# A change to a kernel

A Trainium2 kernel in Tile. Each change is traced through the code before it is run; then its result is given, and at the end why.

## The inputs

From the reference program:

~~~python
D_MODEL = 1024
BATCH = 1
SEQ = 1024
DEPTH = 1
HEAD_DIM = 64
N_Q_HEADS = 8
N_KV_HEADS = 2
Q_REP = N_Q_HEADS // N_KV_HEADS
ATTN_WIDTH = N_Q_HEADS * HEAD_DIM
KV_WIDTH = N_KV_HEADS * HEAD_DIM
WINDOW = 128
ATTN_BLOCK = 128
N_GMLP_GROUPS = 8
GMLP_WIDTH = D_MODEL - ATTN_WIDTH
GMLP_GROUP_DIM = GMLP_WIDTH // N_GMLP_GROUPS
CHUNK = 128
MIX_WIDTH = ATTN_WIDTH + GMLP_WIDTH
IN_WIDTH = ATTN_WIDTH + 2 * KV_WIDTH + 2 * GMLP_WIDTH
N_EXPERTS = 32
TOP_K = 4
D_FF = D_MODEL
SWIGLU_LIMIT = 7.0
SWIGLU_ALPHA = 1.702
MOE_BLOCK = 128
LN_EPS = 1e-5
DEEPNORM_ALPHA = (2.0 * DEPTH) ** 0.25
DEEPNORM_BETA = (8.0 * DEPTH) ** -0.25
NEG_INF = -1e30
kernel_name = "hybrid_swa_sink_gmlp_moe_deepnorm"
~~~

The reference program's inputs, by name, type and shape:

~~~text
x: float32 [1, 1024, 1024]
w_in: float32 [1, 1024, 1792]
b_in: float32 [1, 1792]
sinks: float32 [1, 8]
ln_v_g: float32 [1, 512]
ln_v_b: float32 [1, 512]
w_spatial: float32 [1, 8, 128, 128]
b_spatial: float32 [1, 8, 128]
w_out: float32 [1, 1024, 1024]
b_out: float32 [1, 1024]
ln1_g: float32 [1, 1024]
ln1_b: float32 [1, 1024]
w_router: float32 [1, 1024, 32]
b_router: float32 [1, 32]
w_gate: float32 [1, 32, 1024, 1024]
b_gate: float32 [1, 32, 1024]
w_up: float32 [1, 32, 1024, 1024]
b_up: float32 [1, 32, 1024]
w_down: float32 [1, 32, 1024, 1024]
b_down: float32 [1, 32, 1024]
ln2_g: float32 [1, 1024]
ln2_b: float32 [1, 1024]
~~~

## The kernel

This version passes the check below. Parts that the changes do not touch are left out, as marked.

~~~python
import math
from contextlib import ExitStack
import concourse.bass as bass
import concourse.tile as tile
from concourse import mybir
from concourse._compat import with_exitstack
F32 = mybir.dt.float32
F32R = mybir.dt.float32r
F16 = mybir.dt.float16
I32 = mybir.dt.int32
AF = mybir.ActivationFunctionType
OP = mybir.AluOpType
AX = mybir.AxisListType
PSUM = bass.MemoryType.PSUM
DRAM = bass.MemoryType.DRAM
S, D, NB = 1024, 1024, 8
ALPHA = 2.0 ** 0.25
EPS = 1e-5
NEG = -1e30
SENT = -3.0e38
BIG = 3.0e38
NE = 32
LIMIT = 7.0
HS, WS, ZS = 2.0 ** 4, 2.0 ** 10, 2.0 ** 8
G2S = 2.0 ** 11
# ... lines 26 to 34 stand in the diff
CAP = [CAP[r] for r in ORDER]
NFL = NE * 12
class Layer:
    def __init__(self, tc, ctx, a):
        self.tc, self.nc, self.a = tc, tc.nc, a
        self.base = ctx.enter_context(tc.tile_pool(name="base", bufs=1))
        self.dram = ctx.enter_context(tc.tile_pool(name="dram", bufs=1, space=DRAM))
    def consts(self):
        nc, p, a = self.nc, self.base, self.a
        self.iden = p.tile([128, 128], F32, name="iden")
        self.amask = p.tile([128, 2, 128], F32, name="amask")
        ones = self.amask[:, 0]
        nc.gpsimd.memset(ones, 1.0)
        nc.gpsimd.affine_select(self.iden, ones, pattern=[[-1, 128]], compare_op=OP.is_equal, fill=0.0,
                                base=0, channel_multiplier=1)
        self.i4 = p.tile([128, 32], F32, name="i4")
        nc.gpsimd.tensor_copy(self.i4, self.iden[:, 0:32])
        for g in range(1, 4):
            nc.gpsimd.tensor_add(self.i4, self.i4, self.iden[:, 32 * g:32 * g + 32])
        self.mhalf = p.tile([128, 8], F32, name="mhalf")
        nc.gpsimd.memset(self.mhalf, -0.5)
        self.iden16 = p.tile([128, 128], F16, name="iden16")
        nc.gpsimd.tensor_copy(self.iden16, self.iden)
        self.ones16 = p.tile([128, 128], F16, name="ones16")
        nc.gpsimd.memset(self.ones16, 1.0)
        self.below = p.tile([128, 128], F16, name="below")
        nc.gpsimd.affine_select(self.below, self.ones16, pattern=[[1, 128]], compare_op=OP.is_gt, fill=0.0,
                                base=0, channel_multiplier=-1)
        self.iota1 = p.tile([128, 256], F16, name="iota1")
        nc.gpsimd.iota(self.iota1, pattern=[[1, 256]], base=1, channel_multiplier=0,
                       allow_small_or_imprecise_dtypes=True)
        self.dummy = p.tile([128, 2], F32, name="dummy")
        nc.gpsimd.iota(self.dummy[:, 0:1], pattern=[[1, 1]], base=S, channel_multiplier=1,
                       allow_small_or_imprecise_dtypes=True)
        nc.gpsimd.tensor_scalar(self.dummy[:, 1:2], self.dummy[:, 0:1], -1.0, None, op0=OP.mult)
        self.tri = p.tile([96, 32], F32, name="tri")
        self.ibd = p.tile([96, 96], F32, name="ibd")
        nc.sync.dma_start(self.ibd, a["slots"])
        for g in range(3):
            gs = slice(32 * g, 32 * g + 32)
            nc.gpsimd.affine_select(self.tri[gs], ones[gs, 0:32], pattern=[[-1, 32]], compare_op=OP.is_gt,
                                    fill=0.0, base=0, channel_multiplier=1)
        nc.gpsimd.memset(self.amask, 0.0)
        nc.gpsimd.affine_select(self.amask[:, 0], self.amask[:, 0], pattern=[[1, 128]], compare_op=OP.is_gt,
                                fill=NEG, base=0, channel_multiplier=-1)
        nc.gpsimd.affine_select(self.amask[:, 1], self.amask[:, 1], pattern=[[-1, 128]], compare_op=OP.is_ge,
                                fill=NEG, base=0, channel_multiplier=1)
        self.ecol = p.tile([32, 1], F16, name="ecol")
        nc.gpsimd.iota(self.ecol, pattern=[[1, 1]], base=0, channel_multiplier=1,
                       allow_small_or_imprecise_dtypes=True)
        self.LG = p.tile([128, NB, 36], F32, name="LG")
        nc.gpsimd.memset(self.LG, SENT)
        self.T8 = p.tile([128, NB, 8], F32, name="T8")
        nc.gpsimd.memset(self.T8, SENT)
        self.M = p.tile([128, NB, NE], F16, name="M")
        self.cum = p.tile([128, NB + 1, NE], F16, name="cum")
        nc.gpsimd.memset(self.cum[:, 0], 0.0)
        self.TS = p.tile([96, NB, 128], F16, name="TS")
        self.FH = p.tile([128, NB], F32, name="FH")
# ... lines 94 to 100 left out
    def mixer(self):
# ... lines 102 to 105 left out
        self.v = keep.tile([128, NB, 128], F32, name="v")
        self.u = keep.tile([128, 4, S], F32, name="u")
        self.g = keep.tile([128, NB, 512], F32, name="g")
        self.stages()
        with ExitStack() as right:
            def pool(n):
                return right.enter_context(tc.tile_pool(name=n, bufs=1, side="right"))
            self.pl = pool("pl")
            with ExitStack() as main:
                self.px, self.pwt = (main.enter_context(tc.tile_pool(name=n, bufs=1, side="right")) for n in ("px", "pwt"))
                raw = ExitStack()
                self.prw = raw.enter_context(tc.tile_pool(name="prw", bufs=1, side="right"))
# ... lines 118 to 120 left out
        self.pb = self.left.enter_context(tc.tile_pool(name="pb", bufs=1))
        self.blocks()
    def project(self, raw):
        tc, nc, a = self.tc, self.nc, self.a
        px, pl, pwt, prw, ps = self.px, self.pl, self.pwt, self.prw, self.ps
        nc.gpsimd.memset(self.kbd[0:64, 1], 0.0)
        nc.gpsimd.memset(self.kbd[64:128, 0], 0.0)
        ORD = ["q0", "q1", "k", "g0", "q2", "g1", "q3", "v", "u0", "u1", "u2", "u3"]
        TCOL = {"q0": 0, "q1": 1, "q2": 2, "q3": 3, "k": 4, "v": 5, "u0": 6, "u1": 7, "u2": 8, "u3": 9}
# ... lines 130 to 137 left out
        def split_w(n):
            t = RW.pop(n)
# ... lines 140 to 146 left out
            W.setdefault(units[n][0], []).append((wh, wl))
# ... lines 148 to 156 left out
        def t_mm(i):
            h = seq[i][0]
            (wh, wl), = W.pop(i)
            pt = ps.tile([128, 512], F32, name="psp", bufs=2)
# ... lines 161 to 165 left out
        def t_out(i, pt):
# ... lines 167 to 171 left out
            elif pc == "k":
                for z in range(2):
                    zs = slice(64 * z, 64 * z + 64)
                    nc.vector.tensor_scalar(self.kbd[zs, z, hs], pt[zs], self.bT[zs, c:c + 1], None, op0=OP.add)
            elif pc == "v":
                vt = pl.tile([128, 4, 128], F32, name="vt", bufs=1)
                nc.scalar.activation(vt.rearrange("p a b -> p (a b)"), pt, AF.Identity, bias=self.bT[:, c:c + 1])
                def back():
                    pv = ps.tile([128, 4, 128], F32, name="pst", bufs=2)
# ... lines 181 to 183 left out
                slots.setdefault(i + 1, []).append(back)
            else:
                nc.scalar.activation(self.u[:, c - 6, hs], pt, AF.Gelu_apprx_tanh, bias=self.bT[:, c:c + 1])
        def m_block(i, t, w):
            h, pc = seq[i]
            b, n = 4 * h + t, int(pc[1])
            pm = ps.tile([128, 512], F32, name="psp", bufs=2)
# ... lines 191 to 202 left out
        def ln1(b):
# ... lines 204 to 207 left out
            nc.vector.tensor_reduce(st[:, 0], g, axis=AX.X, op=OP.add)
            nc.vector.tensor_scalar(st[:, 1], st[:, 0], 1.0 / 64, None, op0=OP.mult)
            nc.vector.tensor_sub(g, g, bc(st[:, 1]))
            nc.scalar.activation(sq, g, AF.Square)
        def ln2(b):
            g, st, sq = LN[b]
            nc.vector.tensor_reduce(st[:, 2], sq, axis=AX.X, op=OP.add)
            nc.vector.tensor_scalar(st[:, 2], st[:, 2], 1.0 / 64, EPS, op0=OP.mult, op1=OP.add)
            nc.gpsimd.tensor_tensor(st[:, 3], st[:, 2], self.mhalf, op=OP.pow)
        def ln3(b):
            g, st, sq = LN.pop(b)
# ... lines 219 to 221 left out
        slots = {}
        def later(i, f, *x):
            slots.setdefault(i, []).append(lambda: f(*x))
        P = len(ORD)
        for h in range(2):
            i0 = P * h + ORD.index("g1") + 1
# ... lines 228 to 257 left out
        for i, (h, pc) in enumerate(seq):
# ... lines 259 to 264 left out
            else:
                w = W.pop(i)
# ... lines 267 to 284 left out
            for f in slots.pop(i, []):
# ... lines 286 to 289 left out
    def small_loads(self, pl):
# ... lines 291 to 300 left out
        for g in range(8):
            nc.gpsimd.affine_select(self.wsT[:, g], self.wsT[:, g], pattern=[[1, 128]], compare_op=OP.is_ge, fill=0.0,
                                    base=0, channel_multiplier=-1)
        nc.gpsimd.dma_start(self.bs, a["bs_rep"])
    def stages(self):
        nc, a, p, ps = self.nc, self.a, self.pk, self.ps
# ... lines 307 to 313 left out
        MX = self.MX = {}
        def blocks(b):
            return [(0, b - 1), (1, b)] if b else [(0, b)]
        def scores_mm(b, c):
            k0 = max(b - 1, 0) * 128
            nk = 256 if b else 128
            pp = PS[b, c] = ps.tile([128, 2, 256], F32, name="psc", bufs=2)
            nc.tensor.matmul(pp[:, :, :nk], self.q[:, c, 128 * b:128 * b + 128], self.kbd[:, :, k0:k0 + nk],
                             start=True, stop=True)
        def scores_max(b, c):
# ... lines 324 to 329 left out
            s, st, pp = P[b], ST[b], PS.pop((b, c))
            for z in range(2):
                i = 2 * c + z
                nc.vector.tensor_tensor_reduce(out=s[:, c, z, :nk], in0=pp[:, z, :nk], in1=m0, scale=0.125,
                                               scalar=self.sink[:, i:i + 1], op0=OP.add, op1=OP.max,
                                               accum_out=st[:, 0, i:i + 1])
        def exps(b):
            nk = 256 if b else 128
            s, st = P[b], ST[b]
            nc.vector.tensor_scalar(st[:, 1], st[:, 0], -1.0, None, op0=OP.mult)
# ... lines 340 to 344 left out
        def weigh(b):
            nk = 256 if b else 128
            s, st = P[b], ST.pop(b)
            nc.vector.tensor_add(st[:, 4], st[:, 3], st[:, 2])
            nc.vector.reciprocal(st[:, 4], st[:, 4])
            for i in range(8):
                nc.vector.tensor_scalar(s[:, i // 2, i % 2, :nk], s[:, i // 2, i % 2, :nk], st[:, 4, i:i + 1], None,
                                        op0=OP.mult)
        def turn(b):
            s = P.pop(b)
            for i, kb in blocks(b):
                for z in range(2):
                    pp = ps.tile([128, 4, 128], F32, name="pst", bufs=2)
# ... lines 358 to 365 left out
        def attend_mm(b):
            mh, ml = mixed(b)
            po = PS[b] = ps.tile([128, 4, 128], F32, name="pso", bufs=2)
            n = len(blocks(b))
            for i, kb in blocks(b):
                for z in range(2):
                    nc.tensor.matmul(po[64 * z:64 * z + 64], self.v[:, kb, 64 * z:64 * z + 64], PT.pop((b, i, z)),
                                     start=(i == 0), stop=(i == n - 1))
            nc.scalar.copy(mh[:, 0:4], po)
        def attend_ml(b):
            mh, ml = MX[b]
            nc.vector.tensor_sub(ml[:, 0:4], PS.pop(b), mh[:, 0:4].bitcast(F32))
        def gate(b):
            mh, ml = mixed(b)
            pg = ps.tile([128, 4, 128], F32, name="pso", bufs=2)
# ... lines 381 to 389 left out
        def gate_cp(b):
            mh, ml = mixed(b)
            sg = PS.pop((b, "g"))
            nc.scalar.copy(mh[:, 4:8], sg)
            nc.vector.tensor_sub(ml[:, 4:8], sg, mh[:, 4:8].bitcast(F32))
        for f in (scores_mm, scores_max, exps, gate_cp, weigh, turn, attend_mm, attend_ml, gate):
            setattr(self, f.__name__, f)
    def start_out(self):
        tc, nc, a = self.tc, self.nc, self.a
        pt = self.pt = self.left.enter_context(tc.tile_pool(name="pt", bufs=1))
        XB = self.XB = {}
        def load_xb(b):
            XB[b] = pt.tile([128, D], F32, name="xb", bufs=2)
            nc.sync.dma_start(XB[b], a["x"][b])
# ... lines 404 to 407 left out
        self.load_xb, self.wo_piece = load_xb, wo_piece
        self.wo = [wo_piece(m) for m in range(5)]
    def weights(self):
# ... lines 411 to 413 left out
        def wo_split(m):
# ... lines 415 to 418 left out
            if m < 3:
                self.wo.append(self.wo_piece(m + 5))
        for m in range(4):
            wo_split(m)
        self.turn(1)
        self.gate(1)
        self.gate_cp(1)
        for m in range(4, 8):
            wo_split(m)
            if m == 4:
                self.load_xb(0)
    def blocks(self):
        nc, a = self.nc, self.a
        pb, pt, ps = self.pb, self.pt, self.ps
        XB, MX = self.XB, self.MX
        woh, wol = self.woh, self.wol
        bout = self.row(pb, "b_out", D, nc.sync)
        l1g = self.row(pb, "ln1_g", D)
        l1b = self.row(pb, "ln1_b", D)
        brow = self.row(pb, "b_router", 32)
        wr = pb.tile([128, 8, 32], F32, name="wr")
        nc.gpsimd.dma_start(wr, a["w_r"])
        H, PO, HT, PL, TK = {}, {}, {}, {}, {}
        def xb_mul(b):
            nc.scalar.mul(XB[b], XB[b], ALPHA)
        def xb_add(b):
            nc.gpsimd.tensor_add(XB[b], XB[b], bout)
        def out_mm(b, n):
            mh, ml = MX[b]
            po = PO[b, n] = ps.tile([128, 512], F32, name="psp", bufs=2)
            for k in (4, 5, 6, 7, 0, 1, 2, 3):
                nc.tensor.matmul(po, mh[:, k], woh[n][:, k], start=(k == 4), stop=False)
                nc.tensor.matmul(po, ml[:, k], woh[n][:, k], start=False, stop=False)
                nc.tensor.matmul(po, mh[:, k], wol[n][:, k], start=False, stop=(k == 3))
        def out_add(b, n):
            x = XB[b]
            cs = slice(512 * n, 512 * n + 512)
            nc.vector.tensor_add(x[:, cs], PO.pop((b, n)), x[:, cs])
            if n == 0:
                HT[b] = pb.tile([128, 2, 6], F32, name="bn", bufs=2), pb.tile([128, 4], F32, name="mv", bufs=2)
            nc.vector.bn_stats(HT[b][0][:, n], x[:, cs])
            if n:
                self.scale1(*HT[b])
        def norm1(b):
            x = XB[b]
# ... lines 464 to 470 stand in the diff
            h = XB[b]
            hi = pt.tile([128, 2, D], F16, name="t4k", bufs=3)
            nc.scalar.activation(hi[:, 0], h, AF.Copy, scale=HS)
            nc.vector.scalar_tensor_tensor(hi[:, 1], h, HS, hi[:, 0], op0=OP.mult, op1=OP.subtract,
                                           accum_out=self.FH[:, b:b + 1])
            rows = slice(128 * b, 128 * b + 128)
            nc.sync.dma_start(self.htab[rows], hi.rearrange("p a d -> p (a d)"))
            nc.sync.dma_start(self.h32[rows], h)
            ha = pt.tile([128, D], F32, name="t4k", bufs=3)
# ... lines 480 to 486 stand in the diff
                for c in range(4):
                    k = 4 * n + c
                    nc.tensor.transpose(pp[:, c], h[:, 128 * k:128 * k + 128], self.iden)
                nc.scalar.copy(hT[:, 4 * n:4 * n + 4], pp)
        def route2(b):
            hT = H.pop(b)
            pp = PL[b] = ps.tile([128, 512], F32, name="pst", bufs=2)
            for k in range(8):
                gs = slice(32 * (k % 4), 32 * (k % 4) + 32)
                nc.tensor.matmul(pp[gs, :128], wr[:, k], hT[:, k], start=(k < 4), stop=(k >= 4),
                                 tile_position=(0, 32 * (k % 4)))
        def route2b(b):
            lp = pb.tile([128, 128], F32, name="lp", bufs=1)
            nc.vector.tensor_copy(lp, PL[b][:, :128])
            PL[b] = lp
        def route3(b):
            p2 = ps.tile([128, 512], F32, name="psc", bufs=2)
            nc.tensor.matmul(p2[:, :32], PL.pop(b), self.i4, start=True, stop=True)
            lg = self.LG[:, b, 0:NE]
            nc.vector.tensor_add(lg, p2[:, :32], brow)
            t8 = pb.tile([128, 8], F32, name="t8", bufs=2)
            nc.vector.max(t8, lg)
            gt = pb.tile([128, 44], F32, name="gt", bufs=1)
            nc.vector.tensor_scalar(gt[:, 32:33], t8[:, 0:1], -1.0, None, op0=OP.mult)
            nc.scalar.activation(gt[:, 0:32], lg, AF.Exp, bias=gt[:, 32:33])
            nc.scalar.activation(gt[:, 36:40], t8[:, 0:4], AF.Exp, bias=gt[:, 32:33], accum_out=gt[:, 33:34])
            nc.vector.tensor_copy(self.T8[:, b, 0:4], t8[:, 0:4])
            mr = pb.tile([128, 36], F32, name="mr", bufs=2)
            nc.vector.match_replace(out=mr, in_to_replace=self.T8[:, b], in_values=self.LG[:, b], imm_value=BIG)
            mk = self.M[:, b]
            nc.vector.tensor_scalar(mk, mr[:, 0:NE], 1.0e38, None, op0=OP.is_gt)
            nc.vector.tensor_add(self.cum[:, b + 1], self.cum[:, b], mk)
            TK[b] = gt
        def route4(b):
            gt, mk = TK.pop(b), self.M[:, b]
            p3 = ps.tile([128, 512], F32, name="pst", bufs=2)
            nc.tensor.matmul(p3[:, :32], self.below, mk, start=True, stop=False)
            nc.tensor.matmul(p3[:, :32], self.ones16, self.cum[:, b], start=False, stop=True)
            nc.vector.reciprocal(gt[:, 34:35], gt[:, 33:34])
            nc.vector.scalar_tensor_tensor(gt[:, 0:32], gt[:, 0:32], gt[:, 34:35], mk, op0=OP.mult, op1=OP.mult)
            sk = TK[b] = pb.tile([128, 96], F16, name="sk", bufs=2)
            nc.vector.tensor_copy(sk[:, 32:64], gt[:, 0:32])
            nc.vector.tensor_sub(gt[:, 0:32], gt[:, 0:32], sk[:, 32:64])
            nc.vector.tensor_scalar(sk[:, 64:96], gt[:, 0:32], G2S, None, op0=OP.mult)
            nc.vector.scalar_tensor_tensor(sk[:, 0:32], p3[:, :32], 1.0, mk, op0=OP.add, op1=OP.mult)
        def route5(b):
            p4 = ps.tile([128, 1024], F16, name="pst", bufs=2)
            nc.tensor.transpose(p4[:96, :128], TK.pop(b), self.iden16)
            nc.vector.tensor_copy(self.TS[:, b], p4[:96, :128])
        s = self
        xb_mul(0)
        xb_add(0)
        for b in range(NB + 3):
            def do(f, blk, *x):
                if 0 <= blk < NB:
                    f(blk, *x)
            if b:
                for c in (0, 1):
                    do(s.scores_mm, b + 1, c)
                for c in (0, 1):
                    do(s.scores_max, b + 1, c)
            do(norm1, b - 1)
            if b:
                do(xb_mul, b)
                do(xb_add, b)
                if b > 1:
# ... lines 553 to 558 stand in the diff
                for c in (2, 3):
                    do(s.scores_max, b + 1, c)
                do(s.exps, b + 1)
            do(route2b, b - 2)
            do(norm2, b - 1)
            do(out_mm, b, 0)
# ... lines 565 to 571 stand in the diff
            if b == 0:
                s.attend_mm(1)
                s.attend_ml(1)
            do(out_mm, b, 1)
            if b:
# ... lines 577 to 592 stand in the diff
        w = self.pk.tile([32, 4], F32, name="chw")
        row = self.pk.tile([32, NE], F32, name="chr")
        pr = ps.tile([128, 512], F32, name="pst", bufs=2)
        nc.tensor.matmul(pr[:32, :NE], self.ones16[:, :32], part, start=True, stop=True)
        nc.tensor.matmul(pr[:32, 64:65], part, self.ones16[:, 0:1], start=True, stop=True)
        nc.vector.tensor_copy(row, pr[:32, :NE])
        nc.vector.tensor_copy(w[:, 0:1], pr[:32, 64:65])
        eq = self.pk.tile([32, NE], F32, name="cheq")
        nc.vector.scalar_tensor_tensor(eq, row, w[:, 0:1], self.tri[:32], op0=OP.is_equal, op1=OP.mult)
        nc.vector.scalar_tensor_tensor(eq, row, w[:, 0:1], eq, op0=OP.is_gt, op1=OP.add, accum_out=w[:, 1:2])
# ... lines 603 to 608 stand in the diff
        nc.vector.tensor_copy(self.early, pe[0:1, 0:2])
        nc.vector.tensor_sub(w[:, 2:3], sel[:, 0:1], sel[:, 1:2])
# ... lines 611 to 618 stand in the diff
            if s == NE:
                pieces.append((None, 0, 0))
            prev = [("d", s - 2, 0), ("d", s - 2, 1), ("d", s - 1, 0), ("d", s - 1, 1)]
            for t, (j, hf) in enumerate(((s, 0), (s + 1, 0), (s, 1), (s + 1, 1))):
                if s == NE and t == 2:
                    pieces.append((None, 0, 0))
                for pc in (("g", j, hf), ("u", j, hf), prev[t]):
                    if 0 <= pc[1] < NE:
                        at[pc] = len(pieces)
                        pieces.append(pc)
        self.E, self.BI, self.RAW = {}, {}, {}
    def load(self, i):
        nc, a, E, BI = self.nc, self.a, self.E, self.BI
        if (i, 0) in self.RAW or not 0 <= i < len(self.pieces) or self.pieces[i][0] is None:
            return
        kind, j, hf = self.pieces[i]
        if j not in E:
            src = self.early[0:1, j:j + 1] if j < 2 else self.slot_e[0:1, j:j + 1]
            E[j] = nc.sync.value_load(src, min_val=0, max_val=NE - 1)
            BI[j] = self.praw.tile([128, 24], F32, name="bi", bufs=6)
            nc.sync.dma_start(BI[j], a["b_e"][bass.ds(E[j], 1)].rearrange("o p c -> p (o c)"))
        src = a["w_" + kind][bass.ds(E[j], 1), hf].rearrange("o p k c -> p (o k) c")
        for z in range(2):
            w = self.RAW[i, z] = self.praw.tile([128, 4, 512], F32, name="raw", bufs=RB)
            nc.sync.dma_start(w, src[:, 4 * z:4 * z + 4])
    def rank(self):
        nc, p, ps = self.nc, self.pm, self.psr
        self.V = p.tile([128, NB, NE, 4], F16, name="V")
        nc.gpsimd.memset(self.V[:, :, :, 1:2], 1.0)
        nc.gpsimd.iota(self.V[:, :, :, 0:1], pattern=[[128, NB], [0, NE], [0, 1]], base=0, channel_multiplier=1,
                       allow_small_or_imprecise_dtypes=True)
        self.PP = p.tile([128, NB, NE], F16, name="PP")
        w = p.tile([96, 8], F32, name="rkw")
        row = p.tile([128, NE], F32, name="crow")
        tot = p.tile([128, 3, NE], F16, name="tot")
        nc.vector.tensor_copy(tot, self.cum[:, NB:NB + 1].to_broadcast([128, 3, NE]))
        pr = ps.tile([128, 512], F32, name="pr", bufs=2)
        nc.tensor.matmul(pr[:, :NE], self.ones16, tot[:, 0], start=True, stop=False)
        nc.tensor.matmul(pr[:, :NE], self.ones16[:32], self.bump[:, 0], start=False, stop=True)
        nc.tensor.matmul(pr[:96, 64:65], tot.rearrange("p a e -> p (a e)"), self.ones16[:, 0:1], start=True, stop=False)
        nc.tensor.matmul(pr[:96, 64:65], self.bump.rearrange("p a e -> p (a e)"), self.ones16[:32, 0:1], start=False, stop=True)
        nc.tensor.matmul(pr[:32, 65:66], tot[:, 0], self.ones16[:, 0:1], start=True, stop=True)
        nc.vector.tensor_copy(row, pr[:, :NE])
        nc.vector.tensor_copy(w[:, 0:1], pr[:96, 64:65])
        eq = p.tile([96, NE], F32, name="eq")
        nc.vector.scalar_tensor_tensor(eq, row[:96], w[:, 0:1], self.tri, op0=OP.is_equal, op1=OP.mult)
        nc.vector.scalar_tensor_tensor(eq, row[:96], w[:, 0:1], eq, op0=OP.is_gt, op1=OP.add,
# ... lines 666 to 670 left out
        pe = ps.tile([128, 512], F32, name="pr", bufs=2)
        nc.tensor.matmul(pe[0:1, 0:32], self.ecol, perm[0:32, 0:32], start=True, stop=True)
        nc.tensor.matmul(pe[0:1, 32:64], cnt, perm[0:32, 0:32], start=True, stop=True)
        self.slot_e = p.tile([1, NE], I32, name="slot_e")
        nc.vector.tensor_copy(self.slot_e, pe[0:1, 0:32])
        self.slot_c = p.tile([1, NE], F32, name="slot_c")
        nc.vector.tensor_copy(self.slot_c, pe[0:1, 32:64])
        self.over = p.tile([1, NE + 1], F32, name="over")
        self.first = p.tile([1, NE], F32, name="first")
        for j in range(NE):
            nc.gpsimd.memset(self.first[:, j:j + 1], float(CAP[j]))
        nc.gpsimd.tensor_sub(self.over[:, 0:NE], self.slot_c, self.first)
        for g in range(2):
            pv = ps.tile([128, 4, 128], F32, name="pv", bufs=2)
            for i in range(4):
                nc.tensor.matmul(pv[:, i, :96], self.TS[:, 4 * g + i], perm, start=True, stop=True)
            nc.vector.tensor_copy(self.PP[:, 4 * g:4 * g + 4], pv[:, :, 0:32])
            for i in range(2):
                nc.vector.tensor_copy(self.V[:, 4 * g:4 * g + 4, :, 2 + i], pv[:, :, 32 + 32 * i:64 + 32 * i])
    def moe(self):
        tc, nc, a, pm, ps = self.tc, self.nc, self.a, self.pw, self.psm
        IDX, GW, XG, XT, HID, YT = {}, {}, {}, {}, {}, {}
        def subs(j):
            n = CAP[j]
            return [(0, min(n, 128))] + ([(128, n - 128)] if n > 128 else [])
        def onehot(j):
            n = CAP[j]
            oh = OH[j] = pm.tile([128, NB, n], F16, name="oh", bufs=1)
            nc.vector.tensor_tensor(oh, self.iota1[:, None, :n].to_broadcast([128, NB, n]),
                                    self.PP[:, :, j:j + 1].to_broadcast([128, NB, n]), op=OP.is_equal)
        def rows_of(j):
            oh = OH.pop(j)
            pt = ps.tile([128, 512], F32, name="pt", bufs=2)
            for i, (o, m) in enumerate(subs(j)):
                p4 = PT[j, o] = pt[:, 4 * i:4 * i + 4]
                for b in range(NB):
                    nc.tensor.matmul(p4[:m], oh[:, b, o:o + m], self.V[:, b, j], start=(b == 0), stop=(b == NB - 1))
        def index(j):
            for o, m in subs(j):
                t = pm.tile([128, 4], F32, name="ixf", bufs=4)
                v = nc.gpsimd if IXP else nc.vector
                if IXP:
                    nc.scalar.copy(t[:m], PT.pop((j, o))[:m])
# ... lines 714 to 724 stand in the diff
                nc.gpsimd.indirect_dma_start(out=x[:m], out_offset=None, in_=self.htab,
                                             in_offset=bass.IndirectOffsetOnAxis(ap=IDX[j, o][:m], axis=0))
        XP = {}
        def xpose(j, o, m):
            if o == 0:
                XT[j] = pm.tile([128, 2, 8, CAP[j]], F16, name=f"xt{j % 2}", bufs=XB)
            x = XG.pop((j, o))
            for z in range(2):
                pt = XP[j, o, z] = ps.tile([128, 8, 128], F16, name="pt", bufs=2)
                for k in range(8):
                    nc.tensor.transpose(pt[:, k, :m], x[:m, z * D + 128 * k:z * D + 128 * k + 128],
                                        self.iden16[:m, :m])
        def xcopy(j, o, m):
            for z in range(2):
                nc.scalar.copy(XT[j][:, z, :, o:o + m], XP.pop((j, o, z))[:, :, :m])
        pieces, at, RAW, BI, load = self.pieces, self.at, self.RAW, self.BI, self.load
        W, OH, PT, PG = {}, {}, {}, {}
        nfl = [0]
        self.FL = self.pm.tile([128, NFL], F32, name="FL")
        def hi(i, z):
            if z == 0:
                W[i] = pm.tile([128, 2, 8, 512], F16, name="wsp", bufs=WB)
            nc.scalar.activation(W[i][:, 0, 4 * z:4 * z + 4], RAW[i, z], AF.Copy, scale=WS)
        def lo(i, z):
            t = W[i][:, :, 4 * z:4 * z + 4]
            nc.vector.scalar_tensor_tensor(t[:, 1], RAW.pop((i, z)), WS, t[:, 0], op0=OP.mult, op1=OP.subtract,
                                           accum_out=self.FL[:, nfl[0]:nfl[0] + 1])
            nfl[0] += 1
        def mm(out, w, x, fc):
            n = 0
            for k in range(8):
                for wz, xz in ((0, 0), (0, 1), (1, 0)):
                    nc.tensor.matmul(out, w[:, wz, k, 128 * fc:128 * fc + 128], x[:, xz, k], start=(n == 0), stop=(n == 23))
                    n += 1
        def bc(t, c0, nf, n):
            return t[:, c0:c0 + nf, None].to_broadcast([128, nf, n])
        def groups(j):
            nf = 4 if CAP[j] <= 128 else 2
            return [(f, nf) for f in range(0, 4, nf)]
        def multiply(i):
            kind, j, hf = pieces[i]
            n = CAP[j]
            w = W.pop(i)
            x = (HID if kind == "d" else XT)[j]
            for f, nf in groups(j):
                pt = ps.tile([128, 512], F32, name="p" + kind, bufs=2)
# ... lines 771 to 774 left out
        def evac(k, out, src, bi, c, nf, n):
            if k in EVA:
                for q in range(nf):
                    nc.scalar.activation(out[:, q], src[:, q], AF.Identity, scale=1.0 / (HS * WS), bias=bi[:, c + q:c + q + 1])
            else:
                nc.vector.scalar_tensor_tensor(out, src, 1.0 / (HS * WS), bc(bi, c, nf, n), op0=OP.mult, op1=OP.add)
        def tmp(nm, n, nf):
            return pm.tile([128, 512], F32, name=nm, bufs=2)[:, :nf * n].rearrange("p (f n) -> p f n", n=n)
        def gate1(j, hf, f, nf):
            n, c = CAP[j], 4 * hf + f
            gv = GV[j, c] = tmp("gv", n, nf)
            evac("g", gv, PG.pop(("g", j, hf, f)), BI[j], c, nf, n)
            nc.vector.tensor_scalar(gv, gv, LIMIT, None, op0=OP.min)
        def gate2(j, c):
            nc.scalar.activation(GV[j, c], GV[j, c], AF.Gelu_apprx_sigmoid)
        def glu1(j, hf, f, nf):
            n, c = CAP[j], 4 * hf + f
            if c == 0:
                HID[j] = pm.tile([128, 2, 8, n], F16, name=f"hid{j % 2}", bufs=2)
            uv = UV[j, c] = tmp("uv", n, nf)
            evac("u", uv, PG.pop(("u", j, hf, f)), BI[j], 8 + c, nf, n)
            nc.vector.tensor_scalar(uv, uv, LIMIT, -LIMIT, op0=OP.min, op1=OP.max)
        def glu3(j, c):
            nc.vector.scalar_tensor_tensor(UV[j, c], UV[j, c], 1.0, GV[j, c], op0=OP.add, op1=OP.mult)
        def glu4(j, c, nf):
            nc.scalar.activation(HID[j][:, 0, c:c + nf], UV[j, c], AF.Copy, scale=ZS)
        def glu5(j, c, nf):
            h = HID[j][:, :, c:c + nf]
            nc.vector.scalar_tensor_tensor(h[:, 1], UV[j, c], ZS, h[:, 0], op0=OP.mult, op1=OP.subtract)
        def down(j, hf, f, nf):
            n = CAP[j]
            c = 4 * hf + f
            if c == 0:
                YT[j] = pm.tile([128, 8, n], F32, name="yt", bufs=1)
            nc.vector.scalar_tensor_tensor(YT[j][:, c:c + nf], PG.pop(("d", j, hf, f)), 1.0 / (ZS * WS),
                                           bc(BI[j], 16 + c, nf, n), op0=OP.mult, op1=OP.add)
        YP = {}
        def turn(j, o, m):
            for g in range(2):
                pt = YP[j, o, g] = ps.tile([128, 4, 128], F32, name="pt", bufs=2)
                for i in range(4):
                    nc.tensor.transpose(pt[:m, i], YT[j][:, 4 * g + i, o:o + m], self.iden)
        def combine(j, o, m):
            y = pm.tile([128, D], F32, name="y", bufs=2)
            for g in range(2):
                nc.scalar.activation(y[:m, 512 * g:512 * g + 512], YP.pop((j, o, g))[:m].rearrange("p a b -> p (a b)"),
                                     AF.Copy, scale=GW[j, o][:m])
            nc.gpsimd.indirect_dma_start(out=self.acc, out_offset=bass.IndirectOffsetOnAxis(ap=IDX[j, o][:m], axis=0),
                                         in_=y[:m], in_offset=None, compute_op=OP.add)
        LA, LD = LALD
        n = len(pieces)
# ... lines 826 to 836 stand in the diff
            for nm in names:
                for f, x in ev.pop((i, nm), []):
                    f(*x)
        for i in range(LD):
            load(i)
        for i in range(-6, n + 4):
            run(i, "index", "turn", "xpose")
            kind, j, hf = pieces[i - 1] if 0 < i <= n else (None, 0, 0)
            gr = groups(j)
            sp = [(i + LA, z) for z in range(2)] if 0 <= i + LA < n and pieces[i + LA][0] else []
            def each(k, fn, *x):
                if kind == k:
                    for f, nf in gr:
                        fn(*[{"j": j, "hf": hf, "f": f, "nf": nf, "c": 4 * hf + f}[q] for q in x])
            for st in SEQ[kind]:
                if st == "h0" or st == "h1":
                    for x in sp[int(st[1]):int(st[1]) + 1]:
                        hi(*x)
                elif st == "l0" or st == "l1":
                    for x in sp[int(st[1]):int(st[1]) + 1]:
                        lo(*x)
                elif st == "g1":
                    each("g", gate1, "j", "hf", "f", "nf")
                elif st == "g2":
                    each("g", gate2, "j", "c")
                elif st == "u1":
                    each("u", glu1, "j", "hf", "f", "nf")
                elif st == "u3":
                    each("u", glu3, "j", "c")
                elif st == "u4":
                    each("u", glu4, "j", "c", "nf")
                elif st == "u5":
                    each("u", glu5, "j", "c", "nf")
                elif st == "d1":
                    each("d", down, "j", "hf", "f", "nf")
                else:
                    run(i, st)
            if 0 <= i < n and pieces[i][0]:
                multiply(i)
            run(i, "rows_of")
            if i == n - LD - 1:
                nc.sync.dma_start(self.l2g, a["ln2_g"].to_broadcast([128, D]))
                nc.sync.dma_start(self.l2b, a["ln2_b"].to_broadcast([128, D]))
            if i >= 0:
                load(i + LD)
        assert not ev
    def rescue(self):
        tc, nc, a, pm = self.tc, self.nc, self.a, self.pm
        with tc.tile_pool(name="psq", bufs=1, space=PSUM) as ps:
            bad = pm.tile([128, NFL + NB], F32, name="bad")
            nc.vector.tensor_scalar(bad[:, :NFL], self.FL, 0.0, 0.0, op0=OP.mult, op1=OP.not_equal)
            nc.vector.tensor_scalar(bad[:, NFL:], self.FH, 0.0, 0.0, op0=OP.mult, op1=OP.not_equal)
# ... lines 889 to 892 left out
            pt = ps.tile([128, 512], F32, name="pa", bufs=1)
# ... lines 894 to 898 left out
            nc.vector.tensor_scalar(self.over[:, NE:], ok[0:1], -1.0, 1.0, op0=OP.mult, op1=OP.add)
# ... lines 900 to 903 left out
        with tc.If(some > 0):
            with tc.tile_pool(name="rq", bufs=1) as p, tc.tile_pool(name="psq2", bufs=1, space=PSUM) as ps:
# ... lines 906 to 909 left out
                nc.vector.tensor_scalar(first, first, ok, None, op0=OP.mult)
# ... lines 911 to 916 left out
                for k in range(NB):
# ... lines 918 to 920 left out
                with tc.If(allr > 0):
                    for b in range(NB):
                        x = p.tile([128, D], F32, name="x", bufs=2)
                        nc.sync.dma_start(x, self.h32[128 * b:128 * b + 128])
                        nc.vector.tensor_scalar(x, x, ALPHA, None, op0=OP.mult)
                        nc.sync.dma_start(self.acc[128 * b:128 * b + 128], x)
                with tc.For_i(0, NE, 1) as j:
                    vj = p.tile([128, NB, 4], F16, name="vj")
                    nc.vector.tensor_copy(vj, self.V[:, :, bass.ds(j, 1)].rearrange("p b o c -> p b (o c)"))
                    pj = p.tile([128, NB], F32, name="pj")
                    nc.vector.tensor_copy(pj, self.PP[:, :, bass.ds(j, 1)].rearrange("p b o -> p (b o)"))
                    at = p.tile([128, 1], F32, name="at")
# ... lines 933 to 936 left out
                    nk = nc.values_load(nblk[0:1, bass.ds(j, 1)], min_val=0, max_val=NB)
                    with tc.For_i(0, nk, 1):
                        self.block(p, ps, vj, pj, at, e, bi)
                self.final()
    def block(self, p, ps, vj, pj, at, e, bi):
        nc, a = self.nc, self.a
        io = p.tile([128, 128], F32, name="io")
        nc.vector.tensor_scalar(io, self.iota1[:, :128], at, None, op0=OP.add)
        nc.vector.tensor_scalar(at, at, 128.0, None, op0=OP.add)
        oh = p.tile([128, NB, 128], F16, name="oh")
        for b in range(NB):
            nc.vector.tensor_scalar(oh[:, b], io, pj[:, b:b + 1], None, op0=OP.is_equal)
        pt = ps.tile([128, 512], F32, name="pa", bufs=1)
        for b in range(NB):
            nc.tensor.matmul(pt[:, :4], oh[:, b], vj[:, b], start=(b == 0), stop=(b == NB - 1))
# ... lines 952 to 954 left out
        nc.vector.scalar_tensor_tensor(t[:, 0:1], t[:, 1:2], self.dummy[:, 1:2], t[:, 0:1], op0=OP.mult, op1=OP.add)
        nc.vector.tensor_scalar(ix, t[:, 0:1], self.dummy[:, 0:1], None, op0=OP.add)
        gw = p.tile([128, 1], F32, name="gw")
        nc.vector.scalar_tensor_tensor(gw, t[:, 3:4], 1.0 / G2S, t[:, 2:3], op0=OP.mult, op1=OP.add)
# ... lines 959 to 961 left out
        def turn(src, name):
            dst = p.tile([128, NB, 128], F32, name=name)
            for g in range(2):
                pp = ps.tile([128, 4, 128], F32, name="pb", bufs=2)
# ... lines 966 to 969 left out
        def product(kind, hf, rhs, name):
            w = p.tile([128, 8, 512], F32, name="w", bufs=2)
            nc.sync.dma_start(w, a["w_" + kind][bass.ds(e, 1), hf].rearrange("o p k c -> p (o k) c"))
            pp = ps.tile([128, 4, 128], F32, name=name, bufs=1)
# ... lines 974 to 981 left out
        for hf in range(2):
# ... lines 983 to 991 left out
            nc.vector.scalar_tensor_tensor(hid[:, 4 * hf:4 * hf + 4], uv, 1.0, gv, op0=OP.add, op1=OP.mult)
# ... lines 993 to 997 left out
        nc.vector.tensor_scalar(y, y, gw, None, op0=OP.mult)
        nc.gpsimd.indirect_dma_start(out=self.acc, out_offset=bass.IndirectOffsetOnAxis(ap=ix, axis=0),
                                     in_=y.rearrange("p a b -> p (a b)"), in_offset=None, compute_op=OP.add)
    BY_DVE = (6, 7)
    def final(self):
        nc, a, p = self.nc, self.a, self.pf
        x = [p.tile([128, D], F32, name=f"x{b}") for b in range(NB)]
        st = p.tile([128, NB, 2, 6], F32, name="bn")
        mv = p.tile([128, 4, NB], F32, name="mv")
        def col(k, b):
            return mv[:, k, b:b + 1]
        def stats(b):
# ... lines 1010 to 1012 left out
            nc.vector.tensor_scalar(col(1, b), col(1, b), EPS, None, op0=OP.add)
            nc.gpsimd.tensor_tensor(col(2, b), col(1, b), self.mhalf[:, 0:1], op=OP.pow)
        def scale(b):
            if b in self.BY_DVE:
                nc.vector.scalar_tensor_tensor(x[b], x[b], col(0, b), self.l2g, op0=OP.subtract, op1=OP.mult)
                nc.vector.scalar_tensor_tensor(x[b], x[b], col(2, b), self.l2b, op0=OP.mult, op1=OP.add)
            else:
                nc.vector.tensor_scalar(col(3, b), col(0, b), col(2, b), -1.0, op0=OP.mult, op1=OP.mult)
# ... lines 1021 to 1024 left out
        def add(b):
# ... lines 1026 to 1028 left out
        for b in range(NB):
            nc.sync.dma_start(x[b], self.acc[128 * b:128 * b + 128])
        for i in range(NB + 3):
            for f, d in ((stats, 0), (scale, 1), (mul, 2), (add, 3)):
                if 0 <= i - d < NB:
                    f(i - d)
    def scale1(self, st, mv):
        nc = self.nc
        nc.vector.bn_aggr(mv[:, 0:2], st)
        nc.vector.tensor_scalar(mv[:, 1:2], mv[:, 1:2], EPS, None, op0=OP.add)
        nc.gpsimd.tensor_tensor(mv[:, 2:3], mv[:, 1:2], self.mhalf[:, 0:1], op=OP.pow)
    def scale2(self, mv):
        self.nc.vector.tensor_scalar(mv[:, 3:4], mv[:, 0:1], mv[:, 2:3], -1.0, op0=OP.mult, op1=OP.mult)
    def run(self):
        tc = self.tc
        with tc.manual_schedule():
# ... lines 1045 to 1048 left out
            with ExitStack() as self.left:
                self.pk = self.left.enter_context(tc.tile_pool(name="pk", bufs=1))
                self.ps = self.left.enter_context(tc.tile_pool(name="psx", bufs=1, space=PSUM))
                self.mixer()
            with tc.tile_pool(name="pm", bufs=1) as self.pm:
                with tc.tile_pool(name="psr", bufs=1, space=PSUM) as self.psr:
# ... lines 1055 to 1057 left out
                with tc.tile_pool(name="pw", bufs=1) as self.pw, tc.tile_pool(name="psm", bufs=1, space=PSUM) as self.psm:
                    self.moe()
                self.held.close()
                with tc.tile_pool(name="pf", bufs=1) as self.pf:
# ... lines 1062 to 1094 left out
    slots = np.full((3, 32, 3, NE), -1.0, np.float32)
# ... lines 1096 to 1112 left out
~~~

## The check

Each version is built for the chip and then run in the instruction-level simulator with its race detector on. The run must end, and the outputs must be finite and agree with the reference within bounds. A version can fail by a data race, a semaphore race, a deadlock, NaN or inf, wrong values, a read of memory that it has not written, or a refusal by the build. The simulator fills memory that was never written with NaN and refuses most reads of bytes that still belong to an earlier tile. Tile gives a tile its slot at its first write; tiles of one tag take their slots in the order in which the code first writes them, while other ready work may be reordered; a deadlock over slots is found when the kernel is built.

## Change 1, to the kernel above

~~~diff
--- before.py
+++ after.py
@@ -26,9 +26,9 @@
 CAP = [256, 244, 216, 204, 192, 186, 180, 172, 164, 160, 154, 150, 148, 144, 140, 136,
        132, 130, 126, 124, 120, 118, 114, 110, 106, 104, 102, 98, 96, 92, 88, 80]
 XB, WB, RB, GB, LALD = 1, 3, 6, 4, (2, 4)
-EVA, IXP = "", 0
+EVA, IXP = "g", 1
 EX = ["combine", "xcopy", "onehot", "gather"]
-SEQ = {"g": ["g1", "h0", "l0", "g2", "h1", "l1"] + EX, "u": ["u1", "h0", "l0", "u3", "u4", "h1", "l1", "u5"] + EX,
+SEQ = {"g": ["g1", "h0", "g2", "h1", "l0", "l1"] + EX, "u": ["u1", "h0", "h1", "u3", "l0", "u4", "l1", "u5"] + EX,
        "d": ["d1", "h0", "h1", "l0", "l1"] + EX, None: ["h0", "h1", "l0", "l1"] + EX}
 PAIRS = [0, 8, 7, 9, 6, 10, 5, 11, 4, 12, 3, 13, 2, 14, 1, 15]
 ORDER = [r for i in PAIRS for r in (i, NE - 1 - i)]
@@ -464,7 +464,7 @@
             st, mv = HT.pop(b)
             self.scale2(mv)
             nc.scalar.activation(x, x, AF.Identity, scale=mv[:, 2:3], bias=mv[:, 3:4])
-            nc.gpsimd.tensor_mul(x, x, l1g)
+            (nc.vector if b == NB - 1 else nc.gpsimd).tensor_mul(x, x, l1g)
         def norm2(b):
             nc.vector.tensor_add(XB[b], XB[b], l1b)
         def norm3(b):
@@ -480,7 +480,7 @@
             nc.gpsimd.tensor_scalar(ha, h, ALPHA, None, op0=OP.mult)
             nc.sync.dma_start(self.acc[rows], ha)
         def route1(b):
-            h = XB.pop(b)
+            h = XB[b]
             hT = H[b] = pt.tile([128, 8, 128], F32, name="t4k", bufs=3)
             for n in range(2):
                 pp = ps.tile([128, 4, 128], F32, name="psc", bufs=2)
@@ -553,6 +553,10 @@
                     do(s.attend_ml, b)
             do(route5, b - 3)
             do(route2, b - 2)
+            if b == NB - 1:
+                self.chosen()
+                for i in range(3):
+                    self.load(i)
             if b:
                 for c in (2, 3):
                     do(s.scores_mm, b + 1, c)
@@ -565,7 +569,8 @@
             do(out_add, b, 0)
             if b:
                 do(s.weigh, b + 1)
-            do(norm3, b - 1)
+            if b < NB:
+                do(norm3, b - 1)
             do(route3, b - 2)
             if b:
                 do(s.gate, b + 1)
@@ -577,16 +582,17 @@
                 do(s.turn, b + 1)
                 do(s.gate_cp, b + 1)
             do(route1, b - 1)
+            if b == NB:
+                norm3(b - 1)
             do(out_add, b, 1)
             if b:
                 do(s.attend_mm, b + 1)
             do(route4, b - 2)
+            do(s.load_xb, b + 1)
             if b == NB - 2:
                 self.held.close()
                 self.praw = self.held.enter_context(self.tc.tile_pool(name="praw", bufs=1, side="right"))
-            if b == NB - 1:
-                self.choose(NB - 2)
-            do(s.load_xb, b + 1)
+                self.choose(NB - 3)
     def choose(self, b):
         nc, p, ps = self.nc, self.base, self.ps
         part = self.cum[:, b]
@@ -603,6 +609,10 @@
         sel = self.pk.tile([32, 2], F16, name="chs")
         nc.vector.tensor_scalar(sel[:, 0:1], w[:, 1:2], 0.0, None, op0=OP.is_equal)
         nc.vector.tensor_scalar(sel[:, 1:2], w[:, 1:2], NE - 1.0, None, op0=OP.is_equal)
+        self.sel = w, sel
+    def chosen(self):
+        nc, p, ps = self.nc, self.base, self.ps
+        w, sel = self.sel
         pe = ps.tile([128, 512], F32, name="pst", bufs=2)
         nc.tensor.matmul(pe[0:1, 0:2], self.ecol, sel, start=True, stop=True)
         self.early = p.tile([1, 2], I32, name="early")
@@ -611,8 +621,6 @@
         self.bump = p.tile([32, 3, NE], F16, name="bump")
         for g in range(3):
             nc.vector.tensor_scalar(self.bump[:, g], self.iden[:32, :NE], w[:, 2:3], 2048.0, op0=OP.mult, op1=OP.mult)
-        for i in range(3):
-            self.load(i)
     def plan(self):
         pieces, at = self.pieces, self.at = [], {}
         for s in range(0, NE + 2, 2):
@@ -714,11 +722,10 @@
                 else:
                     nc.vector.tensor_copy(t[:m], PT.pop((j, o))[:m])
                 ix = IDX[j, o] = pm.tile([128, 1], I32, name="ix", bufs=16)
-                v.scalar_tensor_tensor(t[:m, 0:1], t[:m, 1:2], self.dummy[:m, 1:2], t[:m, 0:1],
-                                               op0=OP.mult, op1=OP.add)
+                v.tensor_scalar(t[:m, 0:1], t[:m, 1:2], self.dummy[:m, 1:2], t[:m, 0:1], op0=OP.mult, op1=OP.add)
                 v.tensor_scalar(ix[:m], t[:m, 0:1], self.dummy[:m, 0:1], None, op0=OP.add)
                 gw = GW[j, o] = pm.tile([128, 1], F32, name="gw", bufs=16)
-                v.scalar_tensor_tensor(gw[:m], t[:m, 3:4], 1.0 / G2S, t[:m, 2:3], op0=OP.mult, op1=OP.add)
+                v.tensor_scalar(gw[:m], t[:m, 3:4], 1.0 / G2S, t[:m, 2:3], op0=OP.mult, op1=OP.add)
         def gather(j):
             for o, m in subs(j):
                 x = XG[j, o] = pm.tile([128, 2 * D], F16, name="xg", bufs=GB)
@@ -826,11 +833,12 @@
         ev = {}
         for j in range(NE):
             t = at["g", j, 0]
+            t0 = 3 * j - 6
             for k, (f, d) in enumerate(((onehot, 11), (rows_of, 10), (index, 9), (gather, 8))):
-                ev.setdefault((max(t - d, -6 + k), f.__name__), []).append((f, (j,)))
+                ev.setdefault((max(t - d, t0 + k), f.__name__), []).append((f, (j,)))
             for q, (o, m) in enumerate(subs(j)):
                 for f in (xpose, xcopy):
-                    ev.setdefault((max(t - 3 + q, -2 + q), f.__name__), []).append((f, (j, o, m)))
+                    ev.setdefault((max(t - 3 + q, q - 2 if j == 0 else 1), f.__name__), []).append((f, (j, o, m)))
                 for f in (turn, combine):
                     ev.setdefault((at["d", j, 1] + 2 + q, f.__name__), []).append((f, (j, o, m)))
         def run(i, *names):
~~~

### Trace

1. Hunks in order.
 - `EVA, IXP = "g", 1`: the g evacuation goes to ScalarE. `index` copies PSUM on ScalarE and computes on GpSimd.
 - `SEQ`: reorders h/l steps for "g" and "u" (tags `wsp`, `raw`).
 - `norm1`: block 7's multiply by `l1g` moves to VectorE.
 - `route1`: `XB.pop(b)` becomes `XB[b]`.
 - Block loop: `chosen` and three loads enter at b=7. `norm3(7)` follows `route1(7)`. `load_xb` precedes the pool swap, and `choose(NB - 3)` runs at b=6.
 - `choose` is split, with `self.sel` carrying `w, sel`.
 - `index`: two `scalar_tensor_tensor` become `tensor_scalar` with pointer scalars.
 - `ev`: start times use `t0 = 3 * j - 6`, and `xpose`/`xcopy` floors change.

2. ScalarE evacuation of g. `evac` loops `q` over nf and writes `out[:, q]` from `src[:, q]` with `bias=bi[:, c + q:c + q + 1]`, an fp32 [128,1] column. For j=0, CAP is 256, so nf=2 and c is 0 or 2. For j=1, CAP is 80, nf=4. The old call broadcast the same columns and scale. ScalarE may read PSUM, and activation computes `func(scale * in + bias)` per the Trainium skill's page on ScalarE. The lines storing PG are left out, but the replaced call used `src` against a [128,nf,n] operand, so the indexing matches.

3. Is GpSimd given PSUM in `index`? `nc.scalar.copy(t[:m], PT.pop((j, o))[:m])` moves the values into SBUF tile `ixf` first. GpSimd then sees `t`, `dummy`, `ix` and `gw`, all SBUF, so the PSUM prohibition in the Trainium skill's PSUM page is respected.

4. Arithmetic of the new form. Old: `(t1 * dummy1) + t0`. New: `tensor_scalar(t0, t1, dummy1, t0, mult, add)` gives the same. The output column is also the second scalar; one element per partition is read before its result exists, so aliasing does not alter it. Both pointers are fp32. For `gw`, `t3 * (1/G2S) + t2` is unchanged. The I32 output `ix` keeps the same operation, now on GpSimd. The cross-engine chain ScalarE to GpSimd to gather goes through tiles that Tile tracks, as does `GW` read by `combine` on ScalarE.

5. SEQ. "g": g1, h0, g2, h1, l0, l1. `hi(i, 0)` allocates W before either `lo`, and `RAW.pop` occurs only in `lo`, after both `hi`. "u" is h0, h1, then l0, l1, with u3 before u4 before u5. W has 3 slots: iteration i writes piece i+2, whose slot belonged to piece i-1, and `multiply(i - 1)` was issued one iteration earlier. That multiply needs PSUM evacuated in earlier iterations, so no cycle appears.

6. Does `XB[b]` without pop break the two `xb` slots? The dict entry only survives in Python. `load_xb(7)` at b=6 reuses block 5's slot; `norm3(5)` and `route1(5)` were issued in that iteration before it. `load_xb(8)` is stopped by `blk < NB`. Nothing claims block 7's slot before `norm3(7)` at b=8.

7. `t4k`, 3 slots, around the end. First writes: hi6, ha6, hT6 at b=7, then hT7, hi7, ha7 at b=8. hT7 takes hi6's slot (readers: the htab DMA and residual op). hi7 takes ha6's. ha7 takes hT6's, read by `route2(6)`, which is issued early in b=8. hT7 is read by `route2(7)` at b=9, and no later allocation competes. For b=9 and beyond, `b < NB` skips a call that was already outside range, so every block gets norm3 once.

8. `choose(NB - 3)` at b=6 reads `cum[:, 5]`. `route3(4)` at b=6 writes `cum[:, b + 1]` with b=4, index 5, earlier in the iteration. The `pst` tile `pr` follows `route4(4)`; its consumers are copies in `choose`. `w` and `sel` are `pk` tiles under unique names, kept through `self.sel`.

9. `chosen` at b=7: `pst` order is p4 from `route5(4)`, pp from `route2(5)`, then pe. With two slots pe needs p4's, whose copy to `TS` is already issued; pp waits in the other slot for `route2b(5)`. `pe` is read by the `early` copy, so the next taker can proceed. `early` is written before `value_load`. The three loads take exactly 6 `raw` slots (RB=6), and `praw` was opened at b=6.

10. Could those loads stall SyncE in front of something `early` needs? `early` depends on `choose` and VectorE/TensorE work, not on later SyncE DMAs. The held region was closed after `attend_mm(7)`, at the same loop point as before. At b=7 the score calls and `attend_mm` target block 8 and are skipped.

11. Does an earlier guess change values? Slots 0 and 1 now come from five blocks. `bump` adds plus or minus 2048 to force that order in `rank`. `slot_c` uses `cnt`; the line defining it is left out, but column 65 of `pr` omits bump. `over` compares counts with CAP and `rescue` covers excess rows, so a poorer guess costs work.

12. Event times. Pieces: g0=0, g1=2, g2=8, g3=11, g4=20.
 - j=0: -6, -5, -4, -3; xpose at -2 and -1.
 - j=1 (CAP 80, one sub): -3, -2, -1, 0; xpose at 1; multiply of piece 2 comes at i=2.
 - j=2: 0, 1, 2, 3; xpose 5, 6; multiply at 8.
 - j=3: 3, 4, 5, 6; xpose 8; multiply at 11.
 - j=4 on: `t - d` dominates. The last events stay below n+4, so `assert not ev` holds.

13. `oh` has one slot: onehot(1) at -3 follows rows_of(0) at -5; onehot(2) at 0 follows -2; onehot(3) at 3 follows 1. `xg` has four: 2 for j=0, 1 for j=1 and 2 for j=2, the last two after xpose(0) freed its pair.

14. `pt` banks: rows_of(1) at the end of -2, index(1) first at -1, then xpose(0, 128) takes two tiles. `run(i, "index", "turn", "xpose")` puts the freeing copy first. At i=5, index(3) precedes xpose(2). XT: xcopy(2) at 5 awaits XT[0]'s last reader, `multiply(5)`, issued later on TensorE. That multiply needs W from iteration 3 and evacuations preceding `xcopy`, so it can run while ScalarE waits.

15. Forecast: no fault found. The riskiest new access is the GpSimd index arithmetic; the SBUF copy line closes its PSUM question, and the pointer-scalar form on GpSimd is the remaining uncertainty. The version should pass.

Verdict before the run: it passes the check (chance of passing: 80 in 100).

### Result

The version passed the check.

## Why change 1 passed

A near version deadlocked:

~~~text
DeadlockException: Deadlock detected!
Tile oh_3588 (needed by I-3589, InstTensorTensor from kernel.py::707) is waiting for a slot of tag 'oh' (without tag= or offset=, a tile's tag is its name) of pool 'pw' (bufs=1); all of that tag's slots are held by oh_3586.
Tile raw_3996 (needed by I-3997, InstDMACopy from kernel.py::651) is waiting for a slot of tag 'raw' (without tag= or offset=, a tile's tag is its name) of pool 'praw' (bufs=6); all of that tag's slots are held by raw_3467, raw_3469, raw_3692, raw_3694, raw_3856, raw_3858.
[cut]
~~~

From that version to this one:

~~~diff
--- before.py
+++ after.py
@@ -834,5 +834,5 @@
         for j in range(NE):
             t = at["g", j, 0]
-            t0 = (-6, -3, 0)[min(j, 2)]
+            t0 = 3 * j - 6
             for k, (f, d) in enumerate(((onehot, 11), (rows_of, 10), (index, 9), (gather, 8))):
                 ev.setdefault((max(t - d, t0 + k), f.__name__), []).append((f, (j,)))
~~~

The tight place is tag `oh`, which has `bufs=1`: `onehot(j + 1)` cannot write until `rows_of(j)` has read the previous tile. `t0 = 3 * j - 6` keeps each `rows_of` ahead of the next `onehot` in the code. The piece positions `at["g", j, 0]` for j = 0 to 3 are 0, 2, 8 and 11, so `onehot` runs at -6, -3, 0 and 3, and `rows_of` at -5, -2, 1 and 4.

In the near version `t0` is 0 for j=3, as for j=2. `max(11 - 11, 0)` puts `onehot(3)` at 0, in the same iteration as `onehot(2)`, while `rows_of(2)` comes only at 1. The message fits: one `oh` tile waits for a slot that another holds.

The rest of the cycle is likely, since the message does not name it. A waiting `onehot` stops VectorE, whose instructions `tc.manual_schedule()` keeps in code order. At i=1 the `min` in `gate1` then stalls, so `gate2` stalls on ScalarE ahead of `xcopy(1)`. That leaves both `pt` banks full, which `rows_of(2)` needs. The later `lo` steps stall as well, which fits the second line about `raw`.

The rule used, a slot of one tag passing on in code order, comes from the stated check and the message. That order alone is not fatal: the kernel before the change puts `onehot(0)` and `onehot(1)` both at -6, ahead of `rows_of(0)` at -5, and passes. The deadlock also needs `rows_of(2)` to depend on work queued behind the waiting `onehot(3)`.

The trace in hindsight. The forecast was right. Step 13 decided it, on step 12's times: "onehot(3) at 3 follows 1" is the order that the near version loses.

Step 2 is false in "c is 0 or 2": with `4 * hf + f` and nf=2, c is 0, 2, 4 or 6. Step 10 is false in "at the same loop point as before": `do(s.load_xb, b + 1)` now precedes the close. Step 15's "The riskiest new access is the GpSimd index arithmetic" is a judgement that passes over the one-slot `oh`, where the near version failed.

Step 2 rested partly on the left-out stores to `PG`, step 11 on the left-out `cnt`. The pass settles for the checker that the build accepts the pointer-scalar form on GpSimd. A run on the chip: not run.

To carry over. When start times of pipeline steps are clamped, tabulate the first few trips for each tag with one slot, and check that the last reader of each tile is issued before the next tile's first write, or at least does not depend on work queued behind that write.
